# A change to a kernel

A Trainium2 kernel in Tile. Each change is traced through the code before it is run; then its result is given, and at the end why.

## The inputs

From the reference program:

~~~python
D_MODEL = 1024
BATCH = 1
SEQ = 1024
DEPTH = 2
GRID_W = 64
CTX_LEN = 256
EPS = 1e-6
GDN_HEADS = 4
GDN_DK = 64
GDN_DV = 64
GDN_CONV = 5
GDN_CHUNK = 64
GDN_QK = GDN_HEADS * GDN_DK
GDN_W = GDN_HEADS * GDN_DV
GDN_QKV = 2 * GDN_QK + GDN_W
MLA_HEADS = 8
MLA_Q_RANK = 384
MLA_KV_RANK = 256
MLA_NOPE = 64
MLA_ROPE = 32
MLA_DV = 64
MLA_W = MLA_HEADS * MLA_DV
MLA_SCALE = (MLA_NOPE + MLA_ROPE) ** -0.5
ROPE_THETA = 10000.0
Q_BLOCK = 128
GLA_HEADS = 4
GLA_DK = 32
GLA_DV = 64
GLA_QK = GLA_HEADS * GLA_DK
GLA_W = GLA_HEADS * GLA_DV
GLA_GATE_RANK = 16
GLA_GATE_NORM = 16.0
GLA_CHUNK = 64
MIX_W = GDN_W + MLA_W + GLA_W
IN_SPLITS = (GDN_QKV, GDN_W, 2 * GDN_HEADS, 2 * GDN_HEADS,
             MLA_Q_RANK, MLA_KV_RANK, MLA_ROPE, MLA_W,
             GLA_QK, GLA_QK, GLA_W, GLA_W, 2 * GLA_GATE_RANK)
N_IN = sum(IN_SPLITS)
kernel_name = 'hybrid_gdn_mla_gla_prefix_dit'
_drawn_inputs = setup_inputs
def setup_inputs(seed: int = 0) -> dict:
    key = jax.random.key(seed)
    ks = jax.random.split(key, 20)
    f32 = jnp.float32
    L = DEPTH
    def nrm(k, shape, s):
        return jax.random.normal(k, shape, f32) * s
    def gain(k, shape):
        return 1.0 + 0.02 * jax.random.normal(k, shape, f32)
    dt = jnp.exp(jax.random.uniform(ks[8], (L, 2, GDN_HEADS), f32, math.log(1e-3), math.log(1e-1)))
    return {
        'x': nrm(ks[0], (BATCH, SEQ, D_MODEL), 1.0),
        'c': nrm(ks[1], (BATCH, D_MODEL), 1.0),
        'ctx': nrm(ks[2], (BATCH, CTX_LEN, D_MODEL), 1.0),
        'c_ctx': nrm(ks[3], (D_MODEL,), 1.0),
        'w_ada': nrm(ks[4], (L, D_MODEL, 3 * D_MODEL), 0.5 * D_MODEL ** -0.5),
        'b_ada': nrm(ks[5], (L, 3 * D_MODEL), 0.02),
        'w_in': nrm(ks[6], (L, D_MODEL, N_IN), D_MODEL ** -0.5),
        'gdn_conv_w': nrm(ks[7], (L, GDN_CONV, GDN_QKV), GDN_CONV ** -0.5),
        'gdn_a_log': jnp.log(jax.random.uniform(ks[9], (L, 2, GDN_HEADS), f32, 1.0, 16.0)),
        'gdn_dt_bias': dt + jnp.log(-jnp.expm1(-dt)),
        'gdn_norm_w': gain(ks[10], (L, GDN_DV)),
        'mla_q_norm_w': gain(ks[11], (L, MLA_Q_RANK)),
        'mla_w_uq': nrm(ks[12], (L, MLA_Q_RANK, MLA_HEADS * (MLA_NOPE + MLA_ROPE)), MLA_Q_RANK ** -0.5),
        'mla_kv_norm_w': gain(ks[13], (L, MLA_KV_RANK)),
        'mla_w_ukv': nrm(ks[14], (L, MLA_KV_RANK, MLA_HEADS * (MLA_NOPE + MLA_DV)), MLA_KV_RANK ** -0.5),
        'gla_w_gk': nrm(ks[15], (L, 2, GLA_GATE_RANK, GLA_QK), GLA_GATE_RANK ** -0.5),
        'gla_b_gk': nrm(ks[16], (L, 2, GLA_QK), 0.1),
        'gla_norm_w': gain(ks[17], (L, GLA_DV)),
        'w_out': nrm(ks[18], (L, MIX_W, D_MODEL), MIX_W ** -0.5),
        'final_norm_w': gain(ks[19], (D_MODEL,)),
    }
def setup_inputs(seed=0):
    import zlib
    import numpy as np
    out = dict(_drawn_inputs(seed))
    spreads = {}
    factors = {'ctx': 3.298,
     'c_ctx': 3.898,
     'b_ada': 3.028,
     'gdn_norm_w': 8.0,
     'mla_q_norm_w': 8.0,
     'mla_w_uq': 3.97,
     'mla_kv_norm_w': 8.0,
     'gla_b_gk': 8.0,
     'gla_norm_w': 8.0,
     'final_norm_w': 2.836}
    for name, (base, spread) in spreads.items():
        noise = np.random.default_rng([zlib.crc32(name.encode()), seed]).standard_normal(out[name].shape)
        drawn = base * np.exp(spread * noise) if base else spread * noise
        out[name] = jnp.asarray(drawn.astype(out[name].dtype))
    for name, factor in factors.items():
        out[name] = (out[name] * factor).astype(out[name].dtype)
    return out
~~~

## The kernel

This version passes the check below. Parts that the changes do not touch are left out, as marked.

~~~python
from contextlib import ExitStack
import numpy as np
import concourse.bass as bass
import concourse.tile as tile
from concourse import mybir
from concourse._compat import with_exitstack
F32 = mybir.dt.float32
F32R = mybir.dt.float32r
U32 = mybir.dt.uint32
AF = mybir.ActivationFunctionType
ALU = mybir.AluOpType
AX = mybir.AxisListType
PSUM = bass.MemoryType.PSUM
L = 2
NT = 10
T = 1280
CT = 2
EPS = 1e-6
SC = 96.0 ** -0.5
GROUPS = ((0, 2), (2, 6), (6, 10))
CHUNKS = ((0, 512), (512, 512), (1024, 256))
UPS = 28
KB = 4
QB = 4
QSB = 2
PTB = 2
YMB = 1
PB = 3
ATB = 3
KVB = 3
LA = 3
CV = 5
CV0 = 2
YX = 2
XO = 3
class Net:
    def __init__(self, ctx, tc, ins, out):
        self.tc, self.nc, self.i, self.out = tc, tc.nc, ins, out
        ep = ctx.enter_context
        self.cp = ep(tc.tile_pool(name="const", bufs=1))
        self.lp = ep(tc.tile_pool(name="layer", bufs=1))
        self.consts()
        self.scratch()
    def pool(self, st, name, bufs=1, **kw):
        return st.enter_context(self.tc.tile_pool(name=name, bufs=bufs, reuse_waits="tile", **kw))
    def blk(self, name, dtype=F32):
        return self.bp.tile([128, T], dtype, name=name, tag="b5")
    def pair(self, name, dtype=F32):
        return self.bp.tile([128, 3072], dtype, name=name, tag="b10")
    def w8(self, name, dtype=F32):
        return self.wp.tile([128, 2048], dtype, name=name, tag="w8")
    def g(self, name="g", tag="g"):
        if tag == "l":
            return self.psl.tile([128, 512], F32, name=name, tag=tag, bufs=1)
        return self.ps.tile([128, 512], F32, name=name, tag=tag, bufs=self.psb[tag])
    def S(self, name="S"):
        return self.ps.tile([128, 1536], F32, name=name, tag="S", bufs=self.psb["S"])
    def consts(self):
        nc, cp, I = self.nc, self.cp, self.i
        def load(name, shape, dtype=F32):
            t = cp.tile(shape, dtype, name=name)
            nc.sync.dma_start(t, I[name])
            return t
        def rounded(src, shape, name):
            t = cp.tile(shape, F32R, name=name)
            nc.vector.tensor_copy(t, src)
            return t
# ... lines 68 to 70 left out
        neg = cp.tile([128, 2, 64], F32, name="neg")
# ... lines 72 to 77 left out
        self.ones = cp.tile([128, 128], F32, name="ones")
# ... lines 79 to 81 left out
        self.epsc = cp.tile([128, 4], F32, name="epsc")
# ... lines 83 to 85 left out
        self.mhalf = cp.tile([128, 64], F32, name="mhalf")
# ... lines 87 to 91 left out
        def d(name, shape):
            return [tc.dram_tile(shape, F32, name=f"{name}{l}") for l in range(L)]
# ... lines 94 to 112 left out
    def ada_start(self, l):
        nc, lp, I = self.nc, self.lp, self.i
        if l == 0:
            cc = self.cp.tile([128, 8, 2], F32, name="cc")
            nc.sync.dma_start(cc, I["cc"])
            th = self.cp.tile([128, 8, 2], F32, name="ccth")
            nc.scalar.activation(th, cc, AF.Tanh, scale=0.5)
            self.cT = self.cp.tile([128, 8, 32], F32, name="cT")
# ... lines 121 to 124 left out
        bcol = lp.tile([128, 24], F32, name="bcol", tag="bcol", bufs=2)
        nc.sync.dma_start(bcol, I["b_ada_col"][l])
        sh = lp.tile([128, 8, 2], F32, name="shift", tag="shift", bufs=2)
        sc = lp.tile([128, 8, 2], F32, name="scale", tag="scale", bufs=2)
        gt = lp.tile([128, 8, 2], F32, name="gatec", tag="gatec", bufs=2)
        self.mod[l] = (bcol, sh, sc, gt)
    def ada_piece(self, l, n):
        nc, lp, I = self.nc, self.lp, self.i
        bcol, *cols = self.mod[l]
        ps = self.g("ada", self.adag)
        for kh in range(2):
            w = self.adap.tile([128, 2048], F32, name="wada", tag="w8")
# ... lines 137 to 140 left out
        part = self.adasp.tile([128, 512], F32, name="part", tag="part", bufs=1)
        nc.scalar.copy(part, ps)
        self.ada_wait = (l, n, part)
    def ada_cols(self):
# ... lines 145 to 153 left out
        if n // 2 == 1:
            b1 = lp.tile([128, 4], F32, name="b1", tag="b1", bufs=2)
# ... lines 156 to 158 left out
    def pow_mhalf(self, out, in_, scale, eps, n, pool=None):
        nc = self.nc
        t = (pool or self.sp).tile([128, 64], F32, name="pw", tag="pw")[:, 0:n]
        nc.vector.tensor_scalar(t, in_, scale, eps, ALU.mult, ALU.add)
        nc.gpsimd.tensor_tensor(out, t, self.mhalf[:, 0:n], ALU.pow)
    def h_load(self, l, a, b):
        src = self.i["x_all"] if l == 0 else self.x_d
        if a == 0:
            self.xs = []
        for i in range(a, b):
            x = self.cvp.tile([128, 1288], F32, name="xt", tag="cv", bufs=7)[:, 0:1024]
            self.nc.sync.dma_start(x, src[128 * i:128 * i + 128, :])
            self.xs.append(x)
    def h_stage(self, l, a, b):
        nc, sp = self.nc, self.sp
        V, A, P = nc.vector, nc.scalar, nc.gpsimd
        _, shift, scale, _ = self.mod[l]
        if a == 0:
            self.hi = [self.bp.tile([128, T], F32R, name=f"hhi{k}", tag="h5", bufs=16) for k in range(8)]
            self.lo = [self.bp.tile([128, T], F32R, name=f"hlo{k}", tag="h5", bufs=16) for k in range(8)]
        for i in range(a, b):
            x = self.xs[i]
            junk = sp.tile([128, 1024], mybir.dt.bfloat16, name="junk", tag="junk", bufs=1)
            ssq = sp.tile([128, 1], F32, name="ssq", bufs=3)
            A.activation(junk, x, AF.Square, accum_out=ssq)
            rs = sp.tile([128, 1], F32, name="rs", bufs=3)
# ... lines 185 to 189 left out
        for k in range(8):
# ... lines 191 to 197 left out
            for kk in (k - 1, k):
                ps = pp[:, 512 * (kk % 2):512 * (kk % 2) + w]
                h = sp.tile([128, 512], F32, name="h", tag="h", bufs=2)
# ... lines 201 to 207 left out
    def split_w(self, src, name="w", E=None, w=2048):
        nc = self.nc
        E = E or nc.gpsimd
        hi, lo = (self.w8(name + n, F32R)[:, 0:w] for n in ("hi", "lo"))
        for a in range(0, w, 1024):
            h = slice(a, min(a + 1024, w))
            st = self.wp.tile([128, 1024], F32, name=name + "st", tag="ws", bufs=self.wsb)[:, 0:min(1024, w - a)]
            nc.sync.dma_start(st, src[:, h])
            nc.scalar.copy(hi[:, h], st)
            E.tensor_tensor(lo[:, h], st, hi[:, h].bitcast(F32), ALU.subtract)
        return hi, lo
    def mm3(self, out, lh, ll, rh, rl, first, last):
        mm = self.nc.tensor.matmul
        mm(out, lh, rh, start=first, stop=False)
        mm(out, lh, rl, start=False, stop=False)
        mm(out, ll, rh, start=False, stop=last)
    def chan(self, w, j, lo=0):
        hi, lw = (t.rearrange("p (k n) -> p k n", k=8) for t in w)
        ps = self.S("pin")
        for c0, cn in CHUNKS:
            for k in range(8):
                self.mm3(ps[:, c0:c0 + cn], hi[:, k, 128 * j:128 * j + 128], lw[:, k, 128 * j:128 * j + 128],
                         self.hi[k][:, c0:c0 + cn], self.lo[k][:, c0:c0 + cn], k == 0, k == 7)
        return ps
    def tok(self, w, i, n=256):
        hi, lw = (t.rearrange("p (k n) -> p k n", k=8) for t in w)
        ps = self.g("ptk")
        for k in range(8):
            self.mm3(ps[:, :n], self.hi[k][:, 128 * i:128 * i + 128], self.lo[k][:, 128 * i:128 * i + 128],
                     hi[:, k, :n], lw[:, k, :n], k == 0, k == 7)
        return ps
    def phase_a(self, l):
        nc, sp, lp, I = self.nc, self.sp, self.lp, self.i
        last = l == L - 1
        cw = lp.tile([128, 6, 5], F32, name="cw", tag="cw", bufs=2)
        nc.sync.dma_start(cw, I["conv_w"][l])
        nwb = lp.tile([128, 2, 64], F32, name="nwb", tag="nwb", bufs=2)
# ... lines 245 to 250 left out
        SEG = ((0, 0, 256), (256, 258, 1024))
        C5 = ((0, 512), (512, 512), (1024, 258))
        def ev(eng, dst, ps, sq=None, n=256):
            t = sp.tile([128, 256], F32, name="ev", tag="ev", bufs=2)[:, :n]
            if sq is not None:
                nc.scalar.activation(t, ps, AF.Square, accum_out=sq)
            (nc.vector.tensor_copy if eng == "v" else nc.scalar.copy)(t, ps)
            nc.sync.dma_start(dst, t)
        self.sm = lp.tile([128, NT, 80], F32, name="sm", tag="sm")
        self.cst = lp.tile([128, 3, NT], F32, name="cst", tag="cst")
# ... lines 261 to 276 left out
        self.KQ = [self.kq.tile([128, 2 * T], F32, name=f"KQ{h}", tag="KQ") for h in range(2)]
        def tok_major(src, off, c0, scale):
            for a, b in ((0, 4), (4, 8), (8, 10)):
                ps = self.g("ktr")
                n = 128 * (b - a)
                for i in range(a, b):
                    nc.tensor.transpose(ps[:, 128 * (i - a):128 * (i - a) + 128], src[:, off(i):off(i) + 128], self.ident)
                t = self.cvp.tile([128, 512], F32, name="kts", tag="kts", bufs=2)
                nc.scalar.activation(t[:, :n], ps[:, :n], AF.Copy, scale=scale)
                nc.sync.dma_start(self.ktv_d[l][a:b, :, c0:c0 + 128].rearrange("i p c -> p i c"),
                                  t[:, :n].rearrange("p (i c) -> p i c", c=128))
        def conv(ps, gi, p):
            raw, acc, th = (self.cvp.tile([128, 1288], F32, name=n, tag="cv", bufs=7) for n in ("raw", "acc", "th"))
# ... lines 290 to 328 left out
        wait = []
        for gi in (1, 0, 2):
            w = self.split_w(win[gi])
            for p in range(2):
                wait.append((self.chan(w, p), gi, p))
                if len(wait) > 1 and (gi, p) != (2, 1):
                    conv(*wait.pop(0))
        self.w8kv = w = self.split_w(win[8])
        def ckv(a, b):
            for i in range(a, b):
                ps = self.tok(w, i)
                ev("a", self.ckv_d[l][i], ps[:, 0:256], self.cst[:, 2, i:i + 1])
        ckv(0, CV0)
        conv(*wait.pop(0))
        ckv(CV0, CV)
        conv(*wait.pop(0))
    def phase_a2(self, l):
        nc, sp, lp, I = self.nc, self.sp, self.lp, self.i
        V, A, P = nc.vector, nc.scalar, nc.gpsimd
# ... lines 348 to 351 left out
        def ev():
            return sp.tile([128, 512], F32, name="ev", tag="ev2", bufs=4)
        def silu(ps, n, E=V):
            th, z = ev()[:, :n], ev()[:, :n]
            A.activation(th, ps, AF.Tanh, scale=0.5)
            if E is P:
                A.copy(z, ps)
                P.tensor_scalar(th, th, 1.0, None, ALU.add)
                P.tensor_tensor(z, z, th, ALU.mult)
                return z
            V.scalar_tensor_tensor(z, th, 1.0, ps, ALU.add, ALU.mult)
            return z
# ... lines 364 to 369 left out
        self.nq = nq = lp.tile([128, 5], F32, name="nq", tag="nq")
        nc.sync.dma_start(nq[:, 0:3], I["q_norm_w"][l])
        nc.sync.dma_start(nq[:, 3:5], I["kv_norm_w"][l])
        self.rq, self.rk = (lp.tile([128, NT], F32, name=n, tag=n) for n in ("rq", "rk"))
# ... lines 374 to 389 left out
        for gi in range(2):
            E = V if gi else P
# ... lines 392 to 398 left out
        for i in range(2):
            x = self.ur.tile([128, 256], F32, name="cx0", tag="cx0", bufs=2)
# ... lines 401 to 403 left out
        for z in range(2):
            w = self.split_w(win[10 + z], E=V)
            for i in range(lt0, NT):
# ... lines 407 to 410 left out
                nc.sync.dma_start(self.z_d[l][z, i], t)
    def chan_g(self, w, j, c0, cn):
        hi, lw = (t.rearrange("p (k n) -> p k n", k=8) for t in w)
        ps = self.g("pin")
        for k in range(8):
            self.mm3(ps[:, :cn], hi[:, k, 128 * j:128 * j + 128], lw[:, k, 128 * j:128 * j + 128],
                     self.hi[k][:, c0:c0 + cn], self.lo[k][:, c0:c0 + cn], k == 0, k == 7)
        return ps
    def gdn_columns(self, l):
        nc, sp, I = self.nc, self.sp, self.i
        mm = nc.tensor.matmul
        V, A, P = nc.vector, nc.scalar, nc.gpsimd
        def st(name, n):
            return sp.tile([128, n], F32, name=name, tag=name, bufs=1)
# ... lines 425 to 432 left out
        def v4(t, d):
            return t[:, 40 * d:40 * d + 40].rearrange("q (h i p) -> q h i p", h=2, p=2)
        def smv(c):
            return self.sm[:, :, c:c + 4].rearrange("q i (p h) -> q h i p", h=2)
        def b4(t, d):
            return t[:, 4 * d:4 * d + 4].rearrange("q (p h) -> q h p", h=2).unsqueeze(2).broadcast_to([128, 2, NT, 2])
# ... lines 439 to 442 left out
        A.activation(bt, bt, AF.Tanh, scale=0.5)
        V.tensor_scalar(bt, bt, 1.0, 0.5, ALU.add, ALU.mult)
        self.nbt = nbt = self.sp2.tile([128, 80], F32, name="nbt")
        V.tensor_scalar(nbt, bt, -1.0, None, ALU.mult)
        A.activation(gt, xg, AF.Abs)
        A.activation(gt, gt, AF.Exp, scale=-1.0)
        A.activation(gt, gt, AF.Ln, bias=1.0)
# ... lines 450 to 453 left out
        self.ghi, self.glo = ghi, glo = [self.sp2.tile([128, 80], F32R, name=n) for n in ("ghi", "glo")]
# ... lines 455 to 465 left out
        bes = self.sp2.tile([128, 320], F32, name="bes")
        self.bev = bev = bes.rearrange("q (s m p h) -> q s m p h", m=4, p=2, h=2)
        E6 = E3.rearrange("q (m d h i p) -> q m d h i p", m=4, d=2, h=2, p=2)
        for e in range(2):
            R = slice(64 * e, 64 * e + 64)
# ... lines 471 to 476 left out
    def gdn_prep(self, l):
        nc, sp, lp, I = self.nc, self.sp, self.lp, self.i
        last = l == L - 1
        i0 = CT if last else 0
        mm = nc.tensor.matmul
        V, A, P = nc.vector, nc.scalar, nc.gpsimd
        ghi, glo, nbt = self.ghi, self.glo, self.nbt
        def gm(d, h, E):
            ts = []
            for src in (ghi, glo):
                t = self.bp.tile([128, T], F32R, name="gm", tag="gm", bufs=2)
                E.tensor_tensor(t.rearrange("q (c t) -> q c t", t=64),
                                src.bitcast(F32)[:, 40 * d + 20 * h:40 * d + 20 * h + 20].unsqueeze(2)
                                .broadcast_to([128, 20, 64]),
                                self.mle[:, d, :].unsqueeze(1).broadcast_to([128, 20, 64]), ALU.mult)
                ts.append(t)
            return ts
        ts = [self.gp.tile([128, 2 * T], F32, name="TT", tag="TT", bufs=2) for _ in range(2)]
        self.TT = TT = {(d, h): ts[d][:, T * h:T * h + T] for d in range(2) for h in range(2)}
        for h in range(2):
            D2 = self.pair("D")
            D = [D2[:, 0:T], D2[:, T:2 * T]]
# ... lines 499 to 529 left out
        TD, LT = (self.bp.tile([128, T], F32, name=n, tag="gm", bufs=2) for n in ("TD", "LT"))
# ... lines 531 to 547 left out
        X = self.pair("X").rearrange("b (g n) -> b g n", g=3)
        XT = self.bp.tile([128, T], F32, name="XT", tag="gm", bufs=2)[:, 0:720].rearrange("b (g n) -> b g n", g=3)
# ... lines 550 to 566 left out
        for h in range(2):
            LX = self.pair("LX")
            LoT, W, XT = LT[:, 640 * h:640 * h + 640], LX[:, 0:640], LX[:, T:2 * T]
            for d in range(2):
                tv = TT[d, h].rearrange("s (c t) -> s c t", t=64)
                for q in range(4):
                    Q = slice(32 * q, 32 * q + 32)
# ... lines 574 to 608 left out
    def gdn_scan(self, l):
        nc, sp = self.nc, self.sp
        last = l == L - 1
        mm = nc.tensor.matmul
        V, A, P = nc.vector, nc.scalar, nc.gpsimd
        bev = self.bev
        oS = sp.tile([128, 20 * 256], F32, name="oS", tag="oS", bufs=1)
        S = None
        lanes = [(d, h) for h in range(4) for d in range(2)]
        def hs(h):
            return slice(64 * h, 64 * h + 64)
        def v3(t):
            return t.rearrange("q (h t) -> q h t", t=64)
        for s in range(20):
            cc = (s, 3 - s if s < 4 else 23 - s)
            R = [slice(64 * (c % 2), 64 * (c % 2) + 64) for c in cc]
            def kq(m, d, h):
                return self.KQ[h % 2].rearrange("q (m p i t) -> q m p i t", m=2, p=2, t=64)[R[d], m, h // 2, cc[d] // 2]
            def ci(t, d, h):
                o = 128 * (cc[d] // 2) + 64 * (h // 2)
                return t[d, h % 2][R[d], o:o + 64]
            def be(m):
                return bev[:, s, m].rearrange("q p h -> q (p h)").unsqueeze(2).broadcast_to([128, 4, 64])
            kv = sp.tile([128, 512], F32, name="kv", tag="kv", bufs=KVB)
            for d in range(2):
                nc.sync.dma_start(kv[R[d]], self.ktv_d[l][cc[d] // 2, R[d]])
            kt, vt = kv[:, 0:256], kv[:, 256:512]
            out = not (last and s < 4)
            if out:
                at = sp.tile([128, 2, 128], F32, name="at", tag="at", bufs=ATB)
                for d in range(2):
                    o = T * d + 128 * (cc[d] // 2)
                    nc.sync.dma_start(at[R[d]], self.at_d[l][:, R[d], o:o + 128].rearrange("h q t -> q h t"))
            r = vt
            if S is not None:
                pk = self.g("kS", "l")
                for m in range(2 if out else 1):
                    for d, h in lanes:
                        mm(pk[R[d], 256 * m + 64 * h:256 * m + 64 * h + 64], kq(m, d, h), S[R[d], hs(h)], start=True, stop=True)
                r = sp.tile([128, 256], F32, name="r", tag="r", bufs=1)
                V.tensor_tensor(v3(r), v3(pk[:, 0:256]), be(3), ALU.mult)
                V.tensor_tensor(r, vt, r, ALU.subtract)
                if out:
                    qs = sp.tile([128, 256], F32, name="qs", tag="qs", bufs=1)
                    V.tensor_tensor(v3(qs), v3(pk[:, 256:512]), be(3), ALU.mult)
                yield
            pt = self.g("Tr", "l")
            for d, h in lanes:
                mm(pt[R[d], hs(h)], ci(self.TT, d, h), r[R[d], hs(h)], start=True, stop=True)
            vn = sp.tile([128, 256], F32, name="vn", tag="vn", bufs=1)
            V.tensor_tensor(v3(vn), v3(pt[:, 0:256]), be(0), ALU.mult)
            yield
            pf = self.g("F", "l")
            if s < 19:
                P.tensor_tensor(v3(kt), v3(kt), be(1), ALU.mult)
                for d, h in lanes:
                    mm(pf[R[1 - d], hs(h)], kt[R[d], hs(h)], vn[R[d], hs(h)], start=True, stop=True)
                Sn = sp.tile([128, 256], F32, name="Sg", tag="Sg", bufs=2)
                if S is not None:
                    sd = sp.tile([128, 256], F32, name="sd", tag="sd", bufs=1)
                    for d in range(2):
                        P.tensor_tensor(v3(sd[R[1 - d]]), v3(S[R[d]]), be(2)[R[d]], ALU.mult)
                    V.tensor_tensor(Sn, sd, pf[:, 0:256], ALU.add)
                else:
                    V.tensor_copy(Sn, pf[:, 0:256])
            if out:
                for d, h in lanes:
                    mm(pf[R[d], 256 + 64 * h:256 + 64 * h + 64], at[R[d], h % 2, 64 * (h // 2):64 * (h // 2) + 64], vn[R[d], hs(h)], start=True, stop=True)
                o = oS[:, 256 * s:256 * s + 256]
                if S is not None:
                    V.tensor_tensor(o, qs, pf[:, 256:512], ALU.add)
                else:
                    V.tensor_copy(o, pf[:, 256:512])
            S = Sn
            for j in {3: (0,), 15: (2, 3), 19: (1, 4)}.get(s, ()):
                if last and j == 0:
                    continue
                o = sp.tile([128, 512], F32, name="oG", tag="oG", bufs=2)
                for i in range(2 * j, 2 * j + 2):
                    for e in range(2):
                        c, R = 2 * i + e, slice(64 * e, 64 * e + 64)
                        b = 3 - c if c < 4 else 23 - c
                        P.tensor_tensor(o[R, 256 * (i % 2):256 * (i % 2) + 256], oS[R, 256 * c:256 * c + 256],
                                        oS[R, 256 * b:256 * b + 256], ALU.add)
                self.head_norm(l, 0, o, j)
            yield
    def gla_decays(self, l):
        nc, sp, I = self.nc, self.sp, self.i
        mm = nc.tensor.matmul
        V, A, P = nc.vector, nc.scalar, nc.gpsimd
        bp = self.bp
        wg = bp.tile([32, 2, 128], F32, name="wg", tag="wg", bufs=1)
# ... lines 701 to 703 left out
        bg = sp.tile([128, 2], F32, name="bg", tag="bg", bufs=1)
        nc.sync.dma_start(bg, I["gla_b_gk"][l])
        nbg = sp.tile([128, 2], F32, name="nbg", tag="nbg", bufs=1)
        V.tensor_scalar(nbg, bg, -1.0, None, ALU.mult)
        glT = bp.tile([128, T], F32, name="glT", tag="glT", bufs=1)[0:32]
# ... lines 709 to 713 left out
        for d in range(2):
            u, r = (bp.tile([128, T], F32, name=n, tag=n, bufs=1) for n in ("gu", "gr"))
            for c0, cn in CHUNKS:
                o = slice(c0, c0 + cn)
                ps = self.g("glg", "d")
# ... lines 719 to 726 left out
    def gla_prep(self, l):
        nc, sp, I = self.nc, self.sp, self.i
        V, A, P = nc.vector, nc.scalar, nc.gpsimd
        QQ, KK = (self.bp.tile([128, 2 * T], F32, name=n, tag="b10", bufs=2) for n in ("QQ", "KK"))
# ... lines 731 to 743 left out
    def gla_level(self, l, lev):
        nc, sp = self.nc, self.sp
        mm = nc.tensor.matmul
        V, A, P = nc.vector, nc.scalar, nc.gpsimd
        gq, gk, A32 = (self.lst[n] for n in ("gq", "gk", "A32"))
        lt0 = CT if l == L - 1 else 0
        if lev < 0:
            self.qx = [sp.tile([128, 4, 512], F32, name=f"qx{j}", tag=f"qx{j}", bufs=1) for j in range(2)]
# ... lines 752 to 756 left out
        if lev == 0:
            self.A5 = [self.bp.tile([128, 1024], F32, name="A5", tag="A5", bufs=5) for _ in range(5)]
# ... lines 759 to 761 left out
        for a in range(lt0, NT, step):
# ... lines 763 to 766 left out
            if lev >= 0:
                kc = sp.tile([128, 512], F32, name="kc", tag="kc", bufs=2)[:, :w]
# ... lines 769 to 771 left out
            for hd in range(4):
                H = slice(32 * hd, 32 * hd + 32)
# ... lines 774 to 818 left out
        if lev == 6:
            ts = sp.tile([128, 2, NT], F32, name="tots", tag="tots", bufs=1)
# ... lines 821 to 828 left out
    def alternate(self, op, dst, pair, a, w, h):
        v = pair[:, 128 * a:128 * a + w]
        src = bass.AP(v.tensor, v.offset, [v.ap[0], [T + h, 2], [2 * h, w // (2 * h)], [1, h]])
        op(dst.rearrange("p (b x t) -> p x b t", x=2, t=h), src)
    def gla_scan(self, l):
        nc, sp = self.nc, self.sp
        last = l == L - 1
        mm = nc.tensor.matmul
        V, A, P = nc.vector, nc.scalar, nc.gpsimd
        Q, K, tot = (self.lst[n] for n in ("Q", "K", "tots"))
        def at(i):
            return self.A5[i // 2][:, 512 * (i % 2):512 * (i % 2) + 512]
        oL = [self.bp.tile([128, 512], F32, name="oL", tag="oL", bufs=5) for _ in range(5)]
        order = (tuple(range(10)), (1, 0) + tuple(range(9, 1, -1)))
        S = [None, None]
        for st in range(10):
            vs, kt = [], None
            for d in range(2):
                vv = sp.tile([128, 256], F32, name="gvt", tag="gvt", bufs=4)
                nc.sync.dma_start(vv, self.gv_d[l][order[d][st]])
                vs.append(vv)
            if st < 9:
# ... lines 851 to 854 left out
                kt = sp.tile([128, 256], F32, name="ktl", tag="ktl", bufs=2)
# ... lines 856 to 879 left out
            if st < 9:
# ... lines 881 to 883 left out
                Sn = sp.tile([128, 512], F32, name="Sl", tag="Sl", bufs=2)
# ... lines 885 to 895 left out
    def head_norm(self, l, z, o, j):
        nc, sp = self.nc, self.sp
        if l == L - 1 and j == 0:
            return
        zg = sp.tile([128, 512], F32, name="zgl", tag="zgl", bufs=2)
        nc.sync.dma_start(zg.rearrange("p (i c) -> p i c", c=256), self.z_d[l][z, 2 * j:2 * j + 2].rearrange("i p c -> p i c"))
        sq = sp.tile([128, 512], F32, name="osq", tag="osq", bufs=1)
        nc.scalar.activation(sq, o, AF.Square)
        ss, rs = (sp.tile([128, 8], F32, name=n, tag=n, bufs=2) for n in ("oss", "ors"))
# ... lines 905 to 912 left out
    def up(self, l):
        nc, I = self.nc, self.i
        up = self.upp
        last = l == L - 1
        V, A, P = nc.vector, nc.scalar, nc.gpsimd
        lt0 = CT if last else 0
        nq, rq, rk = self.nq, self.rq, self.rk
        def uo():
            return up.tile([128, 512], F32, name="uo", tag="uo", bufs=5)
        def transposed(src, n, r, i0, c0):
            xs = self.cx0 if n == 2 and i0 == 0 else []
            for i in () if xs else (i0, i0 + 1):
                x = up.tile([128, 384], F32, name="cx", tag="cx", bufs=4)[:, 0:128 * n]
                nc.sync.dma_start(x, src[i])
                A.activation(x, x, AF.Copy, scale=r[:, i:i + 1])
                xs.append(x)
            hi = up.tile([128, 3, 256], F32R, name="cTh", tag="cTh", bufs=2)
            lo = up.tile([128, 3, 256], F32R, name="cTl", tag="cTl", bufs=2)
            for k in range(n):
                ps = self.g("ctr", "u")
                for j, x in enumerate(xs):
                    nc.tensor.transpose(ps[:, 128 * j:128 * j + 128], x[:, 128 * k:128 * k + 128], self.ident)
                t = up.tile([128, 256], F32, name="cs1", tag="cs1", bufs=3)
                A.activation(t, ps[:, 0:256], AF.Copy, scale=nq[:, c0 + k:c0 + k + 1])
                V.tensor_copy(hi[:, k], t)
                V.tensor_tensor(lo[:, k], t, hi[:, k].bitcast(F32), ALU.subtract)
            return hi, lo
        def prod(ps, w, c0, x, k):
            for j in range(k):
                self.mm3(ps, w[0][:, j, c0:c0 + 128], w[1][:, j, c0:c0 + 128], x[0][:, j], x[1][:, j], j == 0, j == k - 1)
        def blocks(w, k):
            return [t.rearrange("p (k n) -> p k n", k=k) for t in w]
# ... lines 945 to 947 left out
        def extra():
            if self.ada_wait:
                self.ada_cols()
                self.ada_wait = None
            if ada_todo:
                self.ada_piece(*ada_todo.pop(0))
# ... lines 954 to 956 left out
        for i0 in range(0, NT, 2):
            x = transposed(self.ckv_d[l], 2, rk, i0, 3)
            O = slice(128 * i0, 128 * i0 + 256)
# ... lines 960 to 994 left out
        for i0 in range(lt0, NT, 2):
            x = transposed(self.cq_d[l], 3, rq, i0, 0)
            O = slice(128 * i0, 128 * i0 + 256)
# ... lines 998 to 1008 left out
            cs = up.tile([128, 2, 256], F32, name="cs", tag="cs", bufs=1)
# ... lines 1010 to 1016 left out
            P.tensor_tensor(t[:, 0:256], t[:, 0:256], t2[:, 256:512], ALU.subtract)
            P.tensor_tensor(t[:, 256:512], t[:, 256:512], t2[:, 0:256], ALU.add)
            for j in range(2):
                nc.sync.dma_start(self.qpe_d[l][:, 16 * j:16 * j + 16, O], t[:, 256 * j:256 * j + 256])
            extra()
            yield
    def attend(self, l, fill=None):
        nc, sp = self.nc, self.ap
        last = l == L - 1
        mm = nc.tensor.matmul
        V, A, P = nc.vector, nc.scalar, nc.gpsimd
        lt0 = CT if last else 0
        kTs, vv = {}, {}
        def load_k(m):
            kTs[m] = []
            vv[m] = self.ab.tile([128, T], F32, name="vv", tag="vv", bufs=2)
            nc.sync.dma_start(vv[m].rearrange("p (i c) -> p i c", c=128),
                              self.v_d[l][:, :, 128 * m:128 * m + 128].rearrange("i p c -> p i c"))
            for hh in range(2):
                st = self.ab.tile([128, T], F32, name="kTs", tag="kTs", bufs=1)
                hi, lo = (self.ab.tile([128, T], F32R, name=nm, tag="kT", bufs=KB) for nm in ("kTh", "kTl"))
                nc.sync.dma_start(st[0:64], self.kn_d[l][m, 64 * hh:64 * hh + 64])
                nc.sync.dma_start(st[64:128], self.kpe_d[l])
                A.copy(hi, st)
                P.tensor_tensor(lo, st, hi.bitcast(F32), ALU.subtract)
                kTs[m].append((hi, lo))
        qTs = {}
        def load_q(m, i0):
            t0 = 128 * i0
            st = sp.tile([128, 2, 256], F32, name="qTs", tag="qTs", bufs=QSB)
            hi, lo = (sp.tile([128, 2, 256], F32R, name=nm, tag="qT", bufs=QB) for nm in ("qTh", "qTl"))
            nc.sync.dma_start(st[0:64], self.qn_d[l][m, :, t0:t0 + 256].rearrange("(h p) t -> p h t", h=2))
            for r in (64, 96):
                nc.sync.dma_start(st[r:r + 32], self.qpe_d[l][2 * m:2 * m + 2, :, t0:t0 + 256].rearrange("h p t -> p h t"))
            A.copy(hi, st)
            P.tensor_tensor(lo, st, hi.bitcast(F32), ALU.subtract)
            zt = sp.tile([128, 256], F32, name="ztl", tag="ztl", bufs=2)
            nc.sync.dma_start(zt, self.zt_d[l][m, :, t0:t0 + 256])
            qTs[m, i0] = (hi, lo, zt)
        groups = [(m, i) for m in range(4) for i in range(lt0, NT, 2)]
        units = [(m, i + j, hh) for m, i in groups for hh in range(2) for j in range(1 if i < CT else 2)]
        sb, mxs, sas, ps, PT, rds = {}, {}, {}, {}, {}, {}
        def scores(u, dst, c0, cn, j=0):
            m, i, hh = units[u]
            q, k = [t[:, hh] for t in qTs[m, i - i % 2][0:2]], kTs[m][hh]
            J = slice(128 * (i % 2 + j), 128 * (i % 2 + j) + 128)
            self.mm3(dst, q[0][:, J], q[1][:, J], k[0][:, c0:c0 + cn], k[1][:, c0:c0 + cn], True, True)
        def prepare(u):
            for v in (u, min(u + LA, len(units) - 1)):
                m, i, hh = units[v]
                if m not in kTs:
                    load_k(m)
                if (m, i - i % 2) not in qTs:
                    load_q(m, i - i % 2)
        def first(u, c0):
            m, i, hh = units[u]
            if i < CT:
                if c0 == 0:
                    sas[u] = sa = self.ps.tile([128, 1024], F32, name="sa", tag="sa", bufs=2)[:, 0:512]
                    for j in range(2):
                        scores(u, sa[:, 256 * j:256 * j + 256], 0, 256, j)
                    mxs[u] = mx = sp.tile([128, 2], F32, name="mx", tag="mx", bufs=4)
                    V.tensor_reduce(mx, sa.rearrange("p (j k) -> p j k", j=2), AX.X, ALU.max, negate=True)
                return
            if c0 == 0:
                sas[u] = self.ps.tile([128, 1024], F32, name="sa", tag="sa", bufs=2)
            scores(u, sas[u][:, c0:c0 + 512], c0, 512)
            if c0 == 512:
                mxs[u] = mx = sp.tile([128, 2], F32, name="mx", tag="mx", bufs=4)
                V.tensor_reduce(mx[:, 0:1], sas[u], AX.X, ALU.max, negate=True)
        def second(u):
            m, i, hh = units[u]
            mx, ta = mxs.pop(u), sas.pop(u)
            if hh == 0 and i % 2 == 0:
                rds[m, i] = sp.tile([128, 2, 2, 2], F32, name="rd", tag="rd", bufs=3)
            r = rds[m, i - i % 2][:, hh, i % 2, :]
            ps[u] = p = self.ab.tile([128, T], F32, name="P", tag="P", bufs=PB)
            if i < CT:
                for j in range(2):
                    J = slice(256 * j, 256 * j + 256)
                    A.activation(p[:, J], ta[:, J], AF.Exp, bias=mx[:, j:j + 1], accum_out=r[:, j:j + 1])
                return
            if u // 2 not in sb:
                sb[u // 2] = self.ps.tile([128, 512], F32, name="sb", tag="sb", bufs=1)
            tb = sb[u // 2][:, 256 * (u % 2):256 * (u % 2) + 256]
            scores(u, tb, 1024, 256)
            V.tensor_reduce(mx[:, 1:2], tb, AX.X, ALU.max, negate=True)
            V.tensor_tensor(mx[:, 0:1], mx[:, 0:1], mx[:, 1:2], ALU.min)
            A.activation(p[:, 1024:T], tb, AF.Exp, bias=mx[:, 0:1], accum_out=r[:, 1:2])
            A.activation(p[:, 0:1024], ta, AF.Exp, bias=mx[:, 0:1], accum_out=r[:, 0:1])
        def transposed(u, ka):
            m, i, hh = units[u]
            nk = NT if i >= CT else 4
            if ka >= nk:
                return
            if ka == 0 and i % 2 == 0:
                PT[hh] = self.ab.tile([128, NT, 256], F32, name="PT", tag="PT", bufs=PTB)
            p, kb = ps[u], min(ka + 4, nk)
            if kb == nk:
                ps.pop(u)
            tp = self.g("ptr", "t")
            for k in range(ka, kb):
                c = k if i >= CT else 2 * (k % 2) + k // 2
                nc.tensor.transpose(tp[:, 128 * (k - ka):128 * (k - ka) + 128], p[:, 128 * c:128 * c + 128], self.ident)
            if i < CT:
                A.copy(PT[hh][:, 0:2, :], tp.rearrange("p (k t) -> p k t", t=256))
            else:
                (V.tensor_copy if ka == 4 else A.copy)(PT[hh][:, ka:kb, 128 * (i % 2):128 * (i % 2) + 128],
                                                       tp[:, 0:128 * (kb - ka)].rearrange("p (k t) -> p k t", t=128))
        def output(m, i):
            nk, rd = NT if i >= CT else CT, rds.pop((m, i))
            po = self.g("O", "t")
            for k in range(nk):
                for h2 in range(2):
                    mm(po[64 * h2:64 * h2 + 64, 0:256], vv[m][:, 128 * k + 64 * h2:128 * k + 64 * h2 + 64],
                       PT[h2][:, k, :], start=(k == 0), stop=(k == nk - 1))
            ri = sp.tile([128, 2, 2], F32, name="ri", tag="ri", bufs=2)
            if i < CT:
                V.reciprocal(ri, rd[:, :, 0, :])
            else:
                V.tensor_tensor(ri, rd[:, :, :, 0], rd[:, :, :, 1], ALU.add)
                V.reciprocal(ri, ri)
            for h2 in range(2):
                dg = sp.tile([128, 256], F32, name="dg", tag="dg", bufs=2)
                for x in range(2):
                    P.tensor_scalar(dg[:, 128 * x:128 * x + 128], self.ident, ri[:, h2, x:x + 1], 0.5, ALU.mult, ALU.mult)
                mm(po[64 * h2:64 * h2 + 64, 256:512], self.ones[:, 0:64], dg, start=True, stop=True)
            zt = qTs[m, i][2]
            V.tensor_tensor(zt, zt, po[:, 256:512], ALU.mult)
            y = sp.tile([128, 256], F32, name="ym", tag="ym", bufs=YMB)
            V.tensor_tensor(y, zt, po[:, 0:256], ALU.mult)
            nc.sync.dma_start(self.yT_d[l][m, :, 128 * i:128 * i + 256], y)
        n = len(units)
        prepare(0)
        first(0, 0)
        first(0, 512)
        for u in range(n + 1):
# ... lines 1154 to 1158 left out
            for x in range(3):
# ... lines 1160 to 1162 left out
                if u + 1 < n and x < 2:
                    first(u + 1, 512 * x)
                    yield
            if u > 0 and (u == n or units[u][0:2] not in (units[u - 1][0:2], (units[u - 1][0], units[u - 1][1] + 1 - 2 * (units[u - 1][1] % 2)))):
                output(units[u - 1][0], units[u - 1][1] - units[u - 1][1] % 2)
                yield
    def proj_start(self, l):
        nc, I = self.nc, self.i
        last = l == L - 1
        lt0 = CT if last else 0
        w0 = 128 * lt0
        mm = nc.tensor.matmul
        V, A, P = nc.vector, nc.scalar, nc.gpsimd
# ... lines 1176 to 1180 left out
        for k in ks:
            self.yh[k], self.yl[k] = (yc.tile([128, T - w0], F32R, name=nm, tag="y5", bufs=2 * len(ks)) for nm in ("yh", "yl"))
        def mla(k):
            for a, b in self.gs:
                w, o = 128 * (b - a), slice(128 * a - w0, 128 * b - w0)
                st = yc.tile([128, 512], F32, name="yst", tag="yst", bufs=2)
                nc.sync.dma_start(st[:, :w], self.yT_d[l][k, :, 128 * a:128 * b])
                nc.scalar.copy(self.yh[2 + k][:, o], st[:, :w])
                (V if k >= 3 else P).tensor_tensor(self.yl[2 + k][:, o], st[:, :w], self.yh[2 + k][:, o].bitcast(F32), ALU.subtract)
# ... lines 1190 to 1192 left out
        self.gate = gate = yc.tile([128, 1024 if last else 2048], F32, name="gate", tag="gate", bufs=1)
        gt = self.mod[l][3]
        for m in range(1 if last else 2):
            for n in range(2):
                ps = self.g("gate", "l")
                dg = yc.tile([128, 512], F32, name="dgc", tag="dgc", bufs=1)
                for c in range(4):
                    V.tensor_scalar(dg[:, 128 * c:128 * c + 128], self.ident, gt[:, 4 * n + c, m:m + 1], None, ALU.mult)
                mm(ps, self.ones, dg, start=True, stop=True)
                A.copy(gate[:, 1024 * m + 512 * n:1024 * m + 512 * n + 512], ps)
        for z in range(2 if last else 1):
# ... lines 1204 to 1208 left out
    def turn_y(self, l, z, a, b, pool, tag):
# ... lines 1210 to 1212 left out
        x = pool.tile([128, 4, 256], F32, name="yx", tag="yx", bufs=1 if l == L - 1 else YX)[:, 0:b - a]
# ... lines 1214 to 1221 left out
    def proj(self, l):
        nc, sp, lp, I = self.nc, self.sp, self.lp, self.i
        last = l == L - 1
        V, A, P = nc.vector, nc.scalar, nc.gpsimd
# ... lines 1226 to 1229 left out
        if not last:
            for k in (6, 7):
                yh[k], yl[k] = (sp.tile([128, T - w0], F32R, name=nm, tag="y5", bufs=4) for nm in ("yh", "yl"))
        src = I["x_all"] if l == 0 else self.x_d
        xs, fss = {}, {}
        def half(i, n2):
            N = slice(512 * n2, 512 * n2 + 512)
            if last and n2 == 0:
                xs[i] = sp.tile([128, 1024], F32, name="xs", tag="xs", bufs=8)
# ... lines 1239 to 1245 left out
            t = xs[i][:, N] if last else sp.tile([128, 512], F32, name="xg", tag="xg", bufs=2)
            V.tensor_tensor(t, ps, gate[:, 1024 * m + 512 * n2:1024 * m + 512 * n2 + 512], ALU.mult)
            x = sp.tile([128, 512], F32, name="xo", tag="xo", bufs=XO)
# ... lines 1249 to 1253 left out
            if n2 == 0:
                fss[i] = sp.tile([128, 2], F32, name="fss", tag="fss", bufs=8)
# ... lines 1256 to 1259 left out
            ssq, rs = (sp.tile([128, 1], F32, name=nm, tag=nm, bufs=2) for nm in ("fsq", "frs"))
            V.tensor_tensor(ssq, fss[i][:, 0:1], fss[i][:, 1:2], ALU.add)
            self.pow_mhalf(rs, ssq, 1.0 / 1024, EPS, 1)
            for n in range(2):
                N = slice(512 * n, 512 * n + 512)
# ... lines 1265 to 1277 left out
        if last:
            fw = sp.tile([128, 1024], F32, name="fw", tag="fw", bufs=1)
# ... lines 1280 to 1316 left out
            def background():
                with sg:
                    self.sp = self.pool(sg, "sS", side="right")
                    yield from self.gdn_scan(l)
                with ExitStack() as sr:
                    self.bp, self.sp = self.pool(sr, "bL", 3, side="right"), self.pool(sr, "sL", side="right")
                    yield from self.gla_prep(l)
                    for lev in range(7):
                        yield from self.gla_level(l, lev)
                    yield from self.gla_scan(l)
# ... lines 1327 to 1358 left out
def tile_dit(ctx, tc, ins, out):
    Net(ctx, tc, ins, out).run()
def layout(inputs):
    f = np.float32
    I = {k: np.asarray(v) for k, v in inputs.items()}
    A = {}
# ... lines 1365 to 1378 left out
        A[n] = I[n]
# ... lines 1380 to 1395 left out
    same = (k[:, None] // 64) == (k[None, :] // 64)
# ... lines 1397 to 1418 left out
    A["c_cosq"] = np.tile(cos.T * f(SC), (8, 1))
    A["c_sinq"] = np.tile(sin.T * f(SC), (8, 1))
    return {k: np.ascontiguousarray(v) for k, v in A.items()}
_OUT = (1, 1024, 1024)
def kernel(**inputs):
# ... lines 1424 to 1429 left out
    for name, a in layout(inputs).items():
        arrays[f"in_{name}_dram"] = a
        aps[name] = nc.dram_tensor(f"in_{name}_dram", a.shape, _mybir.dt.from_np(a.dtype), kind="ExternalInput").ap()
    out = nc.dram_tensor("out_0_dram", _OUT, F32, kind="ExternalOutput").ap()
# ... lines 1434 to 1438 left out
~~~

## The check

Each version is built for the chip and then run in the instruction-level simulator with its race detector on. The run must end, and the outputs must be finite and agree with the reference within bounds. A version can fail by a data race, a semaphore race, a deadlock, NaN or inf, wrong values, a read of memory that it has not written, or a refusal by the build. The simulator fills memory that was never written with NaN and refuses most reads of bytes that still belong to an earlier tile. Tile gives a tile its slot at its first write; tiles of one tag take their slots in the order in which the code first writes them, while other ready work may be reordered; a deadlock over slots is found when the kernel is built.

## Change 1, to the kernel above

~~~diff
--- before.py
+++ after.py
@@ -661,8 +661,15 @@
             pf = self.g("F", "l")
             if s < 19:
                 P.tensor_tensor(v3(kt), v3(kt), be(1), ALU.mult)
-                for d, h in lanes:
-                    mm(pf[R[1 - d], hs(h)], kt[R[d], hs(h)], vn[R[d], hs(h)], start=True, stop=True)
+            for h in range(4):
+                for x in range(2):
+                    for d in range(2):
+                        if x == 0 and s < 19:
+                            mm(pf[R[1 - d], hs(h)], kt[R[d], hs(h)], vn[R[d], hs(h)], start=True, stop=True)
+                        if x == 1 and out:
+                            mm(pf[R[d], 256 + 64 * h:256 + 64 * h + 64], at[R[d], h % 2, 64 * (h // 2):64 * (h // 2) + 64],
+                               vn[R[d], hs(h)], start=True, stop=True)
+            if s < 19:
                 Sn = sp.tile([128, 256], F32, name="Sg", tag="Sg", bufs=2)
                 if S is not None:
                     sd = sp.tile([128, 256], F32, name="sd", tag="sd", bufs=1)
@@ -672,8 +679,6 @@
                 else:
                     V.tensor_copy(Sn, pf[:, 0:256])
             if out:
-                for d, h in lanes:
-                    mm(pf[R[d], 256 + 64 * h:256 + 64 * h + 64], at[R[d], h % 2, 64 * (h // 2):64 * (h // 2) + 64], vn[R[d], hs(h)], start=True, stop=True)
                 o = oS[:, 256 * s:256 * s + 256]
                 if S is not None:
                     V.tensor_tensor(o, qs, pf[:, 256:512], ALU.add)
~~~

### Trace

**1. The diff, hunk by hunk.** All edits are in `gdn_scan`.
- Hunk 1, first part: the loop `for d, h in lanes:` with the state matmuls leaves the `if s < 19:` block. A nest over `h`, `x`, `d` replaces it. `x == 0` issues the state product into `pf[R[1 - d], hs(h)]`, and `x == 1` issues the output product into `pf[R[d], 256 + 64 * h:...]`. Tile `pf` is `self.g("F", "l")`, [128, 512] F32, 2 KiB per partition, one bank, `bufs=1`.
- Hunk 1, second part: `if s < 19:` is reopened before `Sn`. The Vector read of `pf[:, 0:256]` now follows both groups of matmuls.
- Hunk 2: the old output matmuls are removed from `if out:`. Before the change they stood after the Vector instruction that forms `Sn`.
- No pool tag, shape, semaphore call or DRAM tensor changes.

**2. Guards and names.** Is each product still issued as often as before? For `s < 19` the `x == 0` arm runs for 4 heads and 2 directions, 8 matmuls as before. At s = 19 only the `x == 1` arm runs. With `last and s < 4`, `out` is False, so `at` is never named on those trips. For l = 1, s = 4 the tile `at` has been allocated and loaded under `if out:` before the nest. `vn` is written by `V.tensor_tensor(v3(vn), v3(pt[:, 0:256]), be(0), ALU.mult)` above it, and `kt` is scaled on GpSimd first. Names and counts hold.

**3. Values and accumulation bits.** Could the finer interleaving destroy a partial sum? Every matmul here is `start=True, stop=True`, a single-matmul group. A start clears the written bits of the bank over the quadrants it touches, but leaves the data. Columns 64h..64h+63 and 256+64h..256+64h+63 are disjoint across all 16 products per partition half. No product is added to a later one, so clearing costs nothing. The arithmetic in issue order is unchanged.

**4. Which array tile each product uses.** Run the addresses by hand.
- s = 0: `cc = (0, 3)`, so `R[0]` is 0:64 and `R[1]` is 64:128.
- s = 1: `cc = (1, 2)`, so `R[0]` is 64:128 and `R[1]` is 0:64.
- s = 10: `cc = (10, 13)`, so `R[0]` is 0:64 and `R[1]` is 64:128.
- s = 19: `cc = (19, 4)`, so `R[0]` is 64:128 and `R[1]` is 0:64.

The two directions always hold opposite halves. The state product reads `kt[R[d], ...]` and `vn[R[d], ...]` and writes `R[1 - d]`: row tile d, opposite column tile. The output product reads `at[R[d], ...]` and `vn[R[d], ...]` and writes `R[d]`: row tile d, same column tile. Operand start partitions of 0 and 64 are legal for both.

**5. The new issue order at l = 0, s = 0.** `out` is True and s < 19, so h = 0 issues:
- M1, x = 0, d = 0: rows 0:64, output partitions 64:128, columns 0:64.
- M2, x = 0, d = 1: rows 64:128, output partitions 0:64, columns 0:64.
- M3, x = 1, d = 0: rows 0:64, output partitions 0:64, columns 256:320.
- M4, x = 1, d = 1: rows 64:128, output partitions 64:128, columns 256:320.

Then h = 1 begins with M5: rows 0:64, output partitions 64:128, columns 64:128.

M2 and M3 are neighbours. They come from different row tiles (64:128 and 0:64), and both write quadrants 0 and 1 of the one bank of `pf`. M4 and M5 do the same on quadrants 2 and 3. The pattern repeats for every head.

**6. Does anything order M2 before M3 beyond the queue?** The Trainium skill's PSUM page states that different row tiles may not access one PSUM bank at the same time and that software must synchronise them. Its measurement is that two TensorE writes from different row tiles of one tiling mode into one bank × quadrant raise the collision error at 4 or more fp32 columns, and here there are 64. The tensor engine page says matmuls on distinct row groups run concurrently, with starts about 4 ns apart. Matmuls do start and finish in program order, but that leaves their streaming overlapped. Both instructions are on TensorE, where Tile supplies queue order only, and queue order is insufficient across row tiles of one tiling mode. No semaphore lies between them, and disjoint columns do not separate a bank.

**7. Was this overlap already there before the change?** The old order issued all eight state products, each column half fed by a single row tile: partitions 0:64 only from rows 64:128, and the reverse. Then came `V.tensor_tensor(Sn, sd, pf[:, 0:256], ALU.add)` or the `tensor_copy`. That Vector read had to wait for the state products. The output products, in the same bank on another engine, had to wait for the Vector read, because Tile serialises two engines on one bank. The row tile feeding a quadrant therefore switched only behind a completed read. Hunk 1 moves that read below both groups, so the separating wait goes with it. The neighbouring `pk` and `pt` products keep rows and columns both at `R[d]`, one row tile per quadrant, so they do not share the pattern.

**8. Could other work separate M2 from M3?** `background` runs alongside other phases whose TensorE instructions may fall between. Nothing in the printed lines requires one there, and all operands of M2 and M3 are ready together on s = 0 once `vn`, `kt` and `at` exist. `at` arrives by its own DMA, so M3 may wait on that load on some trips. It is requested before the `vn` chain, however, and that wait is not on M2. The hazard recurs four times per step on 19 steps of layer 0 and on s = 4..18 of layer 1, so an accidental gap cannot cover it.

**9. Remaining places.** The Vector reads after the nest see completed matmuls, since Tile serialises two engines on one bank. `o` still reads `pf[:, 256:512]`. The slot of tag `l` is released after the last reader as before, so no new slot wait cycle forms. GpSimd touches `kt`, `sd` and `S` only, never PSUM. SBUF use is unchanged. At s = 19 only output products run, with one row tile per quadrant, and that trip is clean. In layer 1 with s < 4 only state products run, also clean. The omitted parts of `gla_scan` and `gdn_prep` do not bear on this.

**10. Weighing.** Guards, names, values, accumulation bits and slots all hold. One fault stands: in `pf`, adjacent matmuls from opposite row tiles write the same bank and quadrants with no completion wait, first at l = 0, s = 0, h = 0 between the `x == 0, d == 1` and `x == 1, d == 0` products. The forecast is a PSUM bank conflict reported as a data race. The remaining doubt is whether the simulator treats the two row tiles as concurrent.

Verdict before the run: it fails with a data race (chance of passing: 14 in 100).

### Result

The version failed with a data race.

~~~text
PsumBankConflict: PSUM bank conflict (core 0): PE WRITE(F_4793) and the earlier PE WRITE(F_4793) both use PSUM bank 7, partitions 0-31, and nothing orders them: the earlier instruction is PE instruction #3019 and engine PE is only synchronized with PE instructions through #3011. PSUM collision: two Tensor Engine matmuls from different row tiles (stationary operands at SBUF partitions 64 and 0, tiling mode 64x64) write the same PSUM bank quadrant (partitions 0-63 and 0-63) without ordering. The PE array runs different row tiles of one tiling mode concurrently; on trn2 this is NRT error 1004 (PSUM_COLLISION) at 4 or more fp32 columns per matmul and silently wrong sums at 1-2 columns.
Prior Instruction I-4796 :  PE Matmult out=[dt.float32@F_4793_set:[[512, 64], [1, 64]]] in=[dt.float32@vn_4674_set+16384:[[256, 64], [1, 64]], dt.float32@kv_4659_set+32768:[[512, 64], [1, 64]]] start_tensor_calc=True stop_tensor_calc=True tile_size=(64, 64) tile_position=(64, 0) 
Current Instruction I-4797 :  PE Matmult wait:S[DMAHW5_49]>=448 out=[dt.float32@F_4793_set+256:[[512, 64], [1, 64]]] in=[dt.float32@vn_4674_set:[[256, 64], [1, 64]], dt.float32@at_4662_set:[[256, 64], [1, 64]]] start_tensor_calc=True stop_tensor_calc=True tile_size=(64, 64) tile_position=(0, 0) 
~~~

## Trying a fix

Steps 5 and 6 found this: I-4796 is M2 (`kt`, `vn`, row 64) and I-4797 is M3 (`at`, `vn`, row 0), both on partitions 0-63 of bank 7. Each half of `pf` needs one row tile; placing state products at `R[d]` supplies it, and `Sn` crosses halves afterwards.

~~~diff
--- before.py
+++ after.py
@@ -666,5 +666,5 @@
                     for d in range(2):
                         if x == 0 and s < 19:
-                            mm(pf[R[1 - d], hs(h)], kt[R[d], hs(h)], vn[R[d], hs(h)], start=True, stop=True)
+                            mm(pf[R[d], hs(h)], kt[R[d], hs(h)], vn[R[d], hs(h)], start=True, stop=True)
                         if x == 1 and out:
                             mm(pf[R[d], 256 + 64 * h:256 + 64 * h + 64], at[R[d], h % 2, 64 * (h // 2):64 * (h // 2) + 64],
@@ -674,9 +674,10 @@
                 if S is not None:
                     sd = sp.tile([128, 256], F32, name="sd", tag="sd", bufs=1)
+                    P.tensor_tensor(v3(sd), v3(S), be(2), ALU.mult)
                     for d in range(2):
-                        P.tensor_tensor(v3(sd[R[1 - d]]), v3(S[R[d]]), be(2)[R[d]], ALU.mult)
-                    V.tensor_tensor(Sn, sd, pf[:, 0:256], ALU.add)
+                        V.tensor_tensor(Sn[R[1 - d]], sd[R[d]], pf[R[d], 0:256], ALU.add)
                 else:
-                    V.tensor_copy(Sn, pf[:, 0:256])
+                    for d in range(2):
+                        V.tensor_copy(Sn[R[1 - d]], pf[R[d], 0:256])
             if out:
                 o = oS[:, 256 * s:256 * s + 256]
~~~

State and output products now both use row and column half `R[d]`, as `pk` and `pt` do, so no quadrant changes row tile. `sd` stays in `R[d]`; two Vector writes move the sum to `R[1 - d]`, where the next step reads it, and together fill `Sn`. Both inputs of each add start alike. No slot or size changes. The new risk is the Vector output starting 64 partitions away from its inputs, which looks small. Chance of passing: 91 in 100.

The patched version passed the check.

The run confirms that row and column half `R[d]` for both products, with shifted writes of `Sn`, passes; the patched version was not run on a chip. The patch cures the fault and keeps the interleaved nest. It gives up the single Vector write of `Sn`, now two, while the two GpSimd writes of `sd` become one. "Each half of `pf` needs one row tile" is too strong: a wait between row tiles would also serve.

## Why change 1 failed

The deciding rule is in the message and on the PSUM page of the Trainium skill: queue order does not separate different row tiles of one tiling mode in one bank and quadrant, and disjoint columns do not help. Before the change, the Vector read of `pf[:, 0:256]` stood between the two groups and protected these lines. A chip would be harmed: the page measured error 1004 at four or more fp32 columns, and each product has 64.

The trace in hindsight. The forecast was right, and by the true cause. Steps 5 to 7 decided it.

Step 3 is false in "disjoint across all 16 products per partition half": there are 16 products in all, 8 per half.

Step 9 is false in "GpSimd touches `kt`, `sd` and `S` only": in `gdn_scan` it also adds parts of `oS` into `oG`.

Step 8 counts too few in "four times per step": the pair M2 and M3 occurs four times, once per head, and the pair M4 and M5 three times more, since no state product follows the last head. None of these slips changes the fault.

The result settles the doubt of step 10 about row tiles being treated as concurrent, and the wait printed on I-4797, likely for the load of `at`, agrees with step 8 that it is not on M2. The message names no layer or `s`, so the claim of l = 0, s = 0 is likely only.

The patched version leaves the read below both groups and gives each half of `pf` one row tile instead.

To carry over. When matmuls are reordered or merged within one PSUM tile, list for each bank and quadrant the row tile (SBUF start partition) of successive writers, and check that a wait, such as another engine's read of that bank, or an explicit drain still stands wherever the row tile changes between writers of one tiling mode.
